# A change to a kernel

A Trainium2 kernel in Tile. Each change is traced through the code before it is run; then its result is given, and at the end why.

## The inputs

From the reference program:

~~~python
D_MODEL = 1024
BATCH = 1
SEQ = 512
DEPTH = 2
DEC_BATCH = 1
DEC_SEQ = 1024
PAST_LEN = 128
CONV_WIDTH = D_MODEL // 2
CONV_GROUPS = 8
CONV_K = 31
FOURIER_WIDTH = D_MODEL // 2
FOURIER_GROUPS = 4
FOURIER_GROUP_DIM = FOURIER_WIDTH // FOURIER_GROUPS
SHORT_WIDTH = D_MODEL
SHORT_GROUPS = 16
SHORT_K = 3
EPS = 1e-6
N_EVEN = (DEPTH + 1) // 2
N_ODD = DEPTH // 2
IN_EVEN = 2 * CONV_WIDTH + FOURIER_WIDTH + CONV_WIDTH + FOURIER_WIDTH
IN_ODD = 4 * SHORT_WIDTH
MIX_EVEN = CONV_WIDTH + FOURIER_WIDTH
kernel_name = "hybrid_conformer_fnet_shortconv_encoder"
_drawn_inputs = setup_inputs
def setup_inputs(seed: int = 0) -> dict:
    key = jax.random.key(seed)
    ks = jax.random.split(key, 20)
    f32 = jnp.float32
    nrm = lambda k, shape, scale: jax.random.normal(k, shape, f32) * scale
    return {
        "x_prompt": nrm(ks[0], (BATCH, SEQ, D_MODEL), 1.0),
        "x_sample": nrm(ks[1], (DEC_BATCH, DEC_SEQ, D_MODEL), 1.0),
        "ev_norm": 1.0 + nrm(ks[2], (N_EVEN, D_MODEL), 0.02),
        "ev_w_in": nrm(ks[3], (N_EVEN, D_MODEL, IN_EVEN), D_MODEL ** -0.5),
        "ev_conv_w": nrm(ks[4], (N_EVEN, CONV_K, CONV_WIDTH), CONV_K ** -0.5),
        "ev_conv_b": nrm(ks[5], (N_EVEN, CONV_WIDTH), 0.02),
        "ev_ln_g": 1.0 + nrm(ks[6], (N_EVEN, CONV_WIDTH), 0.02),
        "ev_ln_b": nrm(ks[7], (N_EVEN, CONV_WIDTH), 0.02),
        "ev_w_four": nrm(ks[8], (N_EVEN, FOURIER_GROUPS, FOURIER_GROUP_DIM, FOURIER_GROUP_DIM), FOURIER_GROUP_DIM ** -0.5),
        "ev_w_out": nrm(ks[9], (N_EVEN, MIX_EVEN, D_MODEL), MIX_EVEN ** -0.5),
        "od_norm": 1.0 + nrm(ks[10], (N_ODD, D_MODEL), 0.02),
        "od_w_in": nrm(ks[11], (N_ODD, D_MODEL, IN_ODD), D_MODEL ** -0.5),
        "od_conv_w": nrm(ks[12], (N_ODD, SHORT_K, SHORT_WIDTH), SHORT_K ** -0.5),
        "od_conv_b": nrm(ks[13], (N_ODD, SHORT_WIDTH), 0.02),
        "od_w_out": nrm(ks[14], (N_ODD, SHORT_WIDTH, D_MODEL), SHORT_WIDTH ** -0.5),
        "final_norm": 1.0 + nrm(ks[15], (D_MODEL,), 0.02),
    }
def setup_inputs(seed=0):
    import zlib
    import numpy as np
    out = dict(_drawn_inputs(seed))
    spreads = {}
    factors = {'ev_norm': 3.976,
     'ev_conv_b': 4.745,
     'ev_ln_g': 7.57,
     'ev_ln_b': 8.0,
     'od_norm': 3.038,
     'od_conv_b': 24.499,
     'final_norm': 8.178}
    for name, (base, spread) in spreads.items():
        noise = np.random.default_rng([zlib.crc32(name.encode()), seed]).standard_normal(out[name].shape)
        drawn = base * np.exp(spread * noise) if base else spread * noise
        out[name] = __import__('jax').numpy.asarray(drawn.astype(out[name].dtype))
    for name, factor in factors.items():
        out[name] = (out[name] * factor).astype(out[name].dtype)
    return out
~~~

## The kernel

This version passes the check below.

~~~python
import math
from contextlib import ExitStack
import concourse.bass as bass
import concourse.tile as tile
from concourse import mybir
from concourse._compat import with_exitstack
F32 = mybir.dt.float32
F32R = mybir.dt.float32r
I32 = mybir.dt.int32
AF = mybir.ActivationFunctionType
ALU = mybir.AluOpType
P = 128
CH = 512
HF = 256
D = 1024
KD = D // P
EPS = 1e-6
CK = 31
HALO = (CK - 1) // 2
MAGIC = 0x5F3759DF
PC_CW = 0
PC_CB = PC_CW + 4 * CK
PC_LG = PC_CB + 4
PC_LB = PC_LG + 4
PC_N1 = PC_LB + 4
PC_N2 = PC_N1 + 8
PC_N3 = PC_N2 + 8
PC_SW = PC_N3 + 8
PC_SB = PC_SW + 24
PC_END = PC_SB + 8
CC_ID = 0
CC_DFT = P
CC_ALT = CC_DFT + 4 * P
CC_ALP = CC_ALT + HF
CC_END = CC_ALP + 2
class Seq:
    def __init__(self, tag, length, x, out):
        self.tag = tag
        self.T = length
        self.nc = length // CH
        self.x = x
        self.out = out
        self.parts = self.nc
        self.a = []
        self.az = [[None] * 4 for _ in range(self.nc)]
        self.y1 = [[None] * KD for _ in range(self.nc)]
        self.y2 = [[None] * KD for _ in range(self.nc)]
        self.x1 = [[None] * KD for _ in range(self.nc)]
        self.sm2 = [None] * self.nc
@with_exitstack
def encoder(ctx: ExitStack, tc: tile.TileContext, xp, xs, w1, w1o, w2, w2o, wf4, par, cst, dft, outp, outs):
    nc = tc.nc
    BUFS = {"H": 32, "F": 16, "X": 8, "AZ": 4, "T": 8, "ld": 5}
    cpool = ctx.enter_context(tc.tile_pool(name="cpool", bufs=1))
    pool = ctx.enter_context(tc.tile_pool(name="pool", bufs=1))
    psum = ctx.enter_context(tc.tile_pool(name="psum", bufs=1, space=bass.MemoryType.PSUM))
    dram = ctx.enter_context(tc.tile_pool(name="dram", bufs=1, space=bass.MemoryType.DRAM))
    uid = [0]
    def nm(s):
        uid[0] += 1
        return f"{s}_{uid[0]}"
    def pg(tag, s, dt=F32):
        return pool.tile([P, CH], dt, name=nm(s), tag=tag, bufs=BUFS[tag])
    def dp(s, width):
        return pool.tile([P, width], F32, name=nm(s), tag="dp", bufs=4)
    def sm(s, width=4, dt=F32):
        return pool.tile([P, width], dt, name=nm(s), tag="sm", bufs=12)
    def ps(s):
        return psum.tile([P, CH], F32, name=nm(s), tag="mm", bufs=4)
    def ps_st(s, width=CH):
        return psum.tile([P, width], F32, name=nm(s), tag="st", bufs=2)
    S = Seq("s", 1024, xs, outs)
    Q = Seq("p", 512, xp, outp)
    par_sb = cpool.tile([P, PC_END], F32, name="par_sb")
    cst_sb = cpool.tile([P, CC_END], F32, name="cst_sb")
    ones = cpool.tile([P, P], F32, name="ones")
    lnmean = cpool.tile([P, P], F32, name="lnmean")
    nyq = cpool.tile([P, 2], F32R, name="nyq")
    ident = cst_sb[:, CC_ID:CC_ID + P]
    alt = cst_sb[:, CC_ALT:CC_ALT + HF]
    def col(i):
        return par_sb[:, i:i + 1]
    def tt(out, a, b, op):
        nc.vector.tensor_tensor(out=out, in0=a, in1=b, op=op)
    def split(src, tag, s):
        hi = pg(tag, s + "h", F32R)
        lo = pg(tag, s + "l", F32R)
        nc.scalar.copy(hi, src)
        tt(lo, src, hi.bitcast(F32), ALU.subtract)
        return hi, lo
    def load_w(src, m):
        wf = pool.tile([P, KD * P], F32, name=nm("wf"), tag="wf", bufs=2)
        wh = pool.tile([P, KD * P], F32R, name=nm("wh"), tag="wh", bufs=2)
        wl = pool.tile([P, KD * P], F32R, name=nm("wl"), tag="wl", bufs=2)
        nc.sync.dma_start(wf, src[m])
        nc.scalar.copy(wh, wf)
        nc.gpsimd.tensor_tensor(out=wl, in0=wf, in1=wh.bitcast(F32), op=ALU.subtract)
        return wh, wl
    def project(s, w, act, k_major=False):
        out = ps(s)
        wh, wl = w
        if k_major:
            order = [(a, b, k) for k in range(KD) for a, b in ((wh, 0), (wh, 1), (wl, 0))]
        else:
            order = [(a, b, k) for a, b in ((wh, 0), (wh, 1), (wl, 0)) for k in range(KD)]
        for n, (a, b, k) in enumerate(order):
            nc.tensor.matmul(out, a[:, k * P:(k + 1) * P], act[k][b], start=(n == 0), stop=(n == 3 * KD - 1))
        return out
    def inv_sqrt(v):
        y, t, sh = sm("y"), sm("t"), sm("sh", 4, I32)
        nc.vector.tensor_scalar(out=sh, in0=v.bitcast(I32), scalar1=1, scalar2=None,
                                op0=ALU.logical_shift_right)
        nc.vector.tensor_scalar(out=y.bitcast(I32), in0=sh, scalar1=-1.0, scalar2=float(MAGIC),
                                op0=ALU.mult, op1=ALU.add)
        for _ in range(3):
            tt(t, y, y, ALU.mult)
            tt(t, t, v, ALU.mult)
            nc.vector.tensor_scalar(out=t, in0=t, scalar1=-0.5, scalar2=1.5, op0=ALU.mult, op1=ALU.add)
            tt(y, y, t, ALU.mult)
        return y
    def rstd_bcast(acc, n):
        with tc.high_priority():
            cs = ps_st("cs", 4)
            for b in range(4):
                nc.tensor.matmul(cs[:, b:b + 1], acc[:, b * P:(b + 1) * P], ones[:, 0:1], start=True, stop=True)
            v = sm("v")
            nc.vector.tensor_scalar(out=v, in0=cs, scalar1=1.0 / n, scalar2=EPS, op0=ALU.mult, op1=ALU.add)
            y = inv_sqrt(v)
            dg = pool.tile([P, CH], F32, name=nm("dg"), tag="dg", bufs=1)
            for b in range(4):
                nc.vector.tensor_scalar(out=dg[:, b * P:(b + 1) * P], in0=ident, scalar1=y[:, b:b + 1],
                                        scalar2=None, op0=ALU.mult)
            r = ps_st("r")
            nc.tensor.matmul(r, ones, dg, start=True, stop=True)
        return r
    class SqSum:
        def __init__(self):
            self.acc = None
        def add(self, x):
            if self.acc is None:
                self.acc = pool.tile([P, CH], F32, name=nm("acc"), tag="acc", bufs=2)
                nc.scalar.activation(self.acc, x, AF.Square)
            else:
                sq = pg("T", "sq")
                nc.scalar.activation(sq, x, AF.Square)
                tt(self.acc, self.acc, sq, ALU.add)
    def norm_apply(xt, r, gcol):
        res = []
        for k in range(KD):
            h = pg("T", "n")
            nc.vector.scalar_tensor_tensor(out=h, in0=xt[k], scalar=col(gcol + k), in1=r,
                                           op0=ALU.mult, op1=ALU.mult)
            res.append(split(h, "H", "n"))
        return res
    def norm_in(seq, c, tag):
        xt = []
        acc = SqSum()
        for k in range(KD):
            x = pg(tag, "x")
            nc.sync.dma_start(x, seq.x[k, c])
            xt.append(x)
            acc.add(x)
        return norm_apply(xt, rstd_bcast(acc.acc, D), PC_N1)
    def l1_glu(seq, h):
        for j in range(4):
            if seq is S:
                a = dp("a", seq.T + 2 * HALO)
            else:
                a = pool.tile([P, seq.T + 2 * HALO], F32, name=nm("ap"), tag="ap", bufs=4)
            nc.vector.memset(a[:, 0:HALO], 0.0)
            nc.vector.memset(a[:, HALO + seq.T:], 0.0)
            wg = load_w(w1, 4 + j)
            sig = []
            for c in range(seq.nc):
                pq = project("glu", wg, h[c])
                t = pg("T", "sig")
                nc.scalar.activation(t, pq, AF.Sigmoid)
                sig.append(t)
            wv = load_w(w1, j)
            for c in range(seq.nc):
                pq = project("val", wv, h[c])
                tt(a[:, HALO + c * CH:HALO + (c + 1) * CH], pq, sig[c], ALU.mult)
            seq.a.append(a)
    def fold(lo, rev, e, o):
        tt(e, rev, lo, ALU.add)
        tt(o, lo, rev, ALU.subtract)
    def l1_fin(seq, h):
        seq.fold = []
        seq.mid = pool.tile([P, 8], F32, name=nm("mid"), tag="mid" + seq.tag, bufs=1)
        for g in range(4):
            w = load_w(w1, 8 + g)
            mid = seq.mid[:, 2 * g:2 * g + 2]
            if seq is S:
                pa = project("fa", w, h[0])
                lo = pg("T", "xa")
                nc.scalar.copy(lo, pa)
                pb = project("fb", w, h[1])
                e, o = pg("T", "e"), pg("T", "o")
                fold(lo[:, 1:], pb[:, CH - 1:0:-1], e[:, 1:], o[:, 1:])
                ec, es = pg("F", "ec"), pg("F", "es")
                fold(e[:, 1:HF], e[:, CH - 1:HF:-1], ec[:, 1:HF], ec[:, HF + 1:])
                fold(o[:, 1:HF], o[:, CH - 1:HF:-1], es[:, HF + 1:], es[:, 1:HF])
                tt(ec[:, 0:1], pb[:, 0:1], lo[:, 0:1], ALU.add)
                tt(ec[:, HF:HF + 1], lo[:, 0:1], pb[:, 0:1], ALU.subtract)
                nc.gpsimd.memset(es[:, 0:HF + 1:HF], 0.0)
                nc.scalar.copy(mid[:, 0:1], e[:, HF:HF + 1])
                nc.scalar.copy(mid[:, 1:2], o[:, HF:HF + 1])
                seq.fold.append((ec, es))
            else:
                pa = project("fa", w, h[0])
                lo = pg("T", "xa")
                nc.scalar.copy(lo[:, 0:HF + 1], pa[:, 0:HF + 1])
                eo = pg("X", "eo")
                fold(lo[:, 1:HF], pa[:, CH - 1:HF:-1], eo[:, 1:HF], eo[:, HF + 1:])
                nc.scalar.copy(eo[:, 0:1], lo[:, 0:1])
                nc.gpsimd.memset(eo[:, HF:HF + 1], 0.0)
                nc.scalar.copy(mid[:, 0:1], lo[:, HF:HF + 1])
                seq.fold.append((eo[:, 0:HF], eo[:, HF:]))
    def l1_az(seq, h, c, js):
        for j in js:
            w = load_w(w1, 12 + j)
            pq = project("az", w, h[c])
            t = pg("F" if seq is S else "AZ", "az")
            nc.scalar.activation(t, pq, AF.Silu)
            seq.az[c][j] = t
    def fourier(seq):
        base = CC_DFT + (0 if seq is S else 2 * P)
        np_ = seq.parts
        tab = {}
        for part in range(np_):
            for q in range(2):
                t = ld("tb", dft[2 * part + q])
                tab[q, part] = split(t, "X", "tb")
        wf4_sb = ld("w4", wf4)
        wcs = []
        for q in range(2):
            pw = ps_st("wcs")
            nc.tensor.matmul(pw, cst_sb[:, base + q * P:base + (q + 1) * P], wf4_sb, start=True, stop=True)
            t = pg("AZ", "wcs")
            nc.scalar.copy(t, pw)
            wcs.append(t)
        pz = ps_st("zm", 8)
        for g in range(4):
            for i in range(np_):
                nc.tensor.matmul(pz[:, 2 * g + i:2 * g + i + 1], wcs[i][:, g * P:(g + 1) * P],
                                 seq.mid[:, 2 * g + i:2 * g + i + 1], start=True, stop=True)
        zm = pool.tile([P, 8], F32, name=nm("zm"), tag="zm", bufs=1)
        for i in range(np_):
            nc.vector.tensor_copy(zm[:, i:8:2], pz[:, i:8:2])
        for g in range(4):
            z = []
            for q in range(2):
                pq = ps_st("z")
                src = seq.fold[g][q]
                for st in range(2 * np_):
                    sl = slice(st * P, (st + 1) * P)
                    nc.tensor.matmul(pq[:, sl], src[:, sl], wcs[q][:, g * P:(g + 1) * P], start=True, stop=True)
                hi, lo = pg("T", "zh", F32R), pg("T", "zl", F32R)
                wd = np_ * HF
                nc.scalar.copy(hi[:, 0:wd], pq[:, 0:wd])
                tt(lo[:, 0:wd], pq[:, 0:wd], hi[:, 0:wd].bitcast(F32), ALU.subtract)
                z.append((hi, lo))
            pr = []
            for q in range(2):
                pq = ps("pq")
                for part in range(np_):
                    n = 0
                    for st in range(2):
                        zs = slice((2 * part + st) * P, (2 * part + st + 1) * P)
                        ts = slice(st * HF, (st + 1) * HF)
                        th, tl = tab[q, part]
                        for a, b in ((z[q][0], th), (z[q][0], tl), (z[q][1], th)):
                            nc.tensor.matmul(pq[:, part * HF:(part + 1) * HF], a[:, zs], b[:, ts],
                                             start=(n == 0), stop=(n == 5))
                            n += 1
                pr.append(pq)
            pn = ps_st("nq", 2)
            n = 0
            for st in range(2):
                for a in z[0]:
                    nc.tensor.matmul(pn, a[:, st * P:(st + 1) * P], nyq, start=(n == 0), stop=(n == 3))
                    n += 1
            mx = pg("T", "mx")
            nc.vector.scalar_tensor_tensor(out=mx[:, 0:HF], in0=alt, scalar=zm[:, 2 * g:2 * g + 1],
                                           in1=pr[0][:, 0:HF], op0=ALU.mult, op1=ALU.add)
            if seq is S:
                fl, fh = pg("F", "fl"), pg("F", "fh")
                nc.vector.scalar_tensor_tensor(out=mx[:, HF:], in0=alt, scalar=zm[:, 2 * g + 1:2 * g + 2],
                                               in1=pr[1][:, HF:], op0=ALU.mult, op1=ALU.add)
                tt(fl[:, 0:CH:2], mx[:, 0:HF], pr[1][:, 0:HF], ALU.subtract)
                tt(fh[:, CH - 2:0:-2], mx[:, 1:HF], pr[1][:, 1:HF], ALU.add)
                tt(fl[:, 1:CH:2], pr[0][:, HF:], mx[:, HF:], ALU.subtract)
                tt(fh[:, CH - 1:0:-2], pr[0][:, HF:], mx[:, HF:], ALU.add)
                top = fh[:, 0:1]
                fs = [fl, fh]
            else:
                f = pg("X", "f")
                tt(f[:, 0:HF], mx[:, 0:HF], pr[1][:, 0:HF], ALU.subtract)
                tt(f[:, CH - 1:HF:-1], mx[:, 1:HF], pr[1][:, 1:HF], ALU.add)
                top = f[:, HF:HF + 1]
                fs = [f]
            nc.vector.tensor_scalar(out=top, in0=pn[:, 0:1], scalar1=zm[:, 2 * g:2 * g + 1], scalar2=None,
                                    op0=ALU.add)
            for c in range(seq.nc):
                seq.y1[c][4 + g] = fs[c]
    def l1_fz(seq, h):
        for g in range(4):
            w = load_w(w1, 16 + g)
            for c in range(seq.nc):
                pq = project("fz", w, h[c])
                t = pg("T", "fz")
                nc.scalar.activation(t, pq, AF.Silu)
                f = seq.y1[c][4 + g]
                tt(f, f, t, ALU.mult)
    def conv31(seq):
        for j in range(4):
            a = seq.a[j]
            acc = psum.tile([P, seq.T], F32, name=nm("cv"), tag="cv", bufs=1)
            w0 = PC_CW + j * CK
            nc.vector.tensor_scalar(out=acc, in0=a[:, 0:seq.T], scalar1=col(w0), scalar2=col(PC_CB + j),
                                    op0=ALU.mult, op1=ALU.add)
            for t in range(1, CK):
                nc.vector.scalar_tensor_tensor(out=acc, in0=a[:, t:t + seq.T], scalar=col(w0 + t), in1=acc,
                                               op0=ALU.mult, op1=ALU.add)
            nc.scalar.copy(a[:, 0:seq.T], acc)
    def layer_norm(seq, c):
        v = [seq.a[j][:, c * CH:(c + 1) * CH] for j in range(4)]
        t = pg("T", "ls")
        tt(t, v[0], v[1], ALU.add)
        tt(t, t, v[2], ALU.add)
        tt(t, t, v[3], ALU.add)
        with tc.high_priority():
            mu = ps_st("mu")
            nc.tensor.matmul(mu, lnmean, t, start=True, stop=True)
        acc = SqSum()
        for j in range(4):
            tt(v[j], v[j], mu, ALU.subtract)
            acc.add(v[j])
        r = rstd_bcast(acc.acc, 512)
        for j in range(4):
            tt(v[j], v[j], r, ALU.mult)
            nc.scalar.activation(v[j], v[j], AF.Silu, bias=col(PC_LB + j), scale=col(PC_LG + j))
            tt(v[j], v[j], seq.az[c][j], ALU.mult)
            seq.y1[c][j] = v[j]
    def l1_out(seq, c):
        act = [None] * KD
        for k in (4, 5, 6, 7, 0, 1, 2, 3):
            act[k] = split(seq.y1[c][k], "H", "y")
        acc = seq.sm2[c] = SqSum()
        for m in range(KD):
            w = load_w(w1o, m)
            xr = ld("xr", seq.x[m, c])
            pq = project("o1", w, act, m == 0)
            x1 = pg("T", "x1")
            tt(x1, pq, xr, ALU.add)
            sp = dram.tile([P, CH], F32, name=nm("x1d"), tag=f"x1d{seq.tag}{c}{m}", bufs=1)
            nc.sync.dma_start(sp, x1)
            seq.x1[c][m] = sp
            acc.add(x1)
    def norm_mid(seq, c):
        r = rstd_bcast(seq.sm2[c].acc, D)
        return norm_apply([ld("x1r", seq.x1[c][k]) for k in range(KD)], r, PC_N2)
    def l2_in(seq, h, j, skew=False):
        T = seq.T
        cs = range(seq.nc)
        w0 = PC_SW + 3 * j
        def tile_of(s, width):
            if seq is S:
                return dp(s, width)
            return pool.tile([P, width], F32, name=nm(s), tag="ap", bufs=4)
        tp = tile_of("tp", T + 2)
        nc.vector.memset(tp[:, 0:1], 0.0)
        nc.vector.memset(tp[:, T + 1:T + 2], 0.0)
        u = {}
        def do_u(w, c):
            pq = project("u", w, h[c])
            u[c] = pg("T", "u")
            nc.scalar.copy(u[c], pq)
        def do_c(w, c):
            pq = project("c", w, h[c])
            tt(tp[:, 1 + c * CH:1 + (c + 1) * CH], pq, u[c], ALU.mult)
        wu = load_w(w2, j)
        wc = load_w(w2, 16 + j)
        if skew:
            for c in cs:
                do_u(wu, c)
                do_c(wc, c)
        else:
            for c in cs:
                do_u(wu, c)
            for c in cs:
                do_c(wc, c)
        v = tile_of("v", T)
        nc.vector.tensor_scalar(out=v, in0=tp[:, 0:T], scalar1=col(w0), scalar2=col(PC_SB + j),
                                op0=ALU.mult, op1=ALU.add)
        for t in range(1, 3):
            nc.vector.scalar_tensor_tensor(out=v, in0=tp[:, t:t + T], scalar=col(w0 + t), in1=v,
                                           op0=ALU.mult, op1=ALU.add)
        wz = load_w(w2, 24 + j)
        for c in cs:
            pq = project("z", wz, h[c])
            t = pg("T", "z")
            nc.scalar.activation(t, pq, AF.Silu)
            vs = v[:, c * CH:(c + 1) * CH]
            tt(vs, vs, t, ALU.mult)
        wb = load_w(w2, 8 + j)
        for c in cs:
            pq = project("b", wb, h[c])
            y = pg("F", "y2")
            tt(y, pq, v[:, c * CH:(c + 1) * CH], ALU.mult)
            seq.y2[c][j] = y
    def l2_out(seq, c):
        act = [split(seq.y2[c][k], "H", "ys") for k in range(KD)]
        acc = SqSum()
        xt = []
        for m in range(KD):
            w = load_w(w2o, m)
            xr = ld("xr2", seq.x1[c][m])
            pq = project("o2", w, act, m == 0)
            x2 = pg("X", "x2")
            tt(x2, pq, xr, ALU.add)
            acc.add(x2)
            xt.append(x2)
        r = rstd_bcast(acc.acc, D)
        for m in range(KD):
            o = pg("T", "o")
            nc.vector.scalar_tensor_tensor(out=o, in0=xt[m], scalar=col(PC_N3 + m), in1=r,
                                           op0=ALU.mult, op1=ALU.mult)
            nc.sync.dma_start(seq.out[m, c], o)
    def ld(s, src):
        t = pg("ld", s)
        nc.sync.dma_start(t, src)
        return t
    nc.vector.memset(ones, 1.0)
    nc.vector.memset(lnmean, 1.0 / 512.0)
    nc.sync.dma_start(par_sb, par)
    nc.sync.dma_start(cst_sb, cst)
    nc.scalar.copy(nyq, cst_sb[:, CC_ALP:CC_ALP + 2])
    hs = [norm_in(S, 0, "F"), norm_in(S, 1, "F")]
    l1_glu(S, hs)
    l1_fin(S, hs)
    fourier(S)
    l1_fz(S, hs)
    l1_az(S, hs, 0, range(4))
    hq = [norm_in(Q, 0, "X")]
    l1_az(S, hs, 1, range(4))
    l1_glu(Q, hq)
    l1_fin(Q, hq)
    fourier(Q)
    l1_fz(Q, hq)
    l1_az(Q, hq, 0, range(4))
    conv31(S)
    layer_norm(S, 0)
    l1_out(S, 0)
    layer_norm(S, 1)
    l1_out(S, 1)
    gs = [norm_mid(S, 0), norm_mid(S, 1)]
    for j in range(8):
        l2_in(S, gs, j, j == 0)
    conv31(Q)
    layer_norm(Q, 0)
    l1_out(Q, 0)
    l2_out(S, 0)
    l2_out(S, 1)
    gq = [norm_mid(Q, 0)]
    for j in range(8):
        l2_in(Q, gq, j)
    l2_out(Q, 0)
def kernel(**inputs):
    import numpy as np
    import concourse.bacc as bacc
    from concourse.bass_utils import run_bass_kernel_spmd
    f32 = np.float32
    def acts(x):
        t = x.shape[1]
        return np.ascontiguousarray(x[0].T.reshape(KD, P, t // CH, CH).transpose(0, 2, 1, 3))
    def weight(w):
        m = w.shape[1] // P
        return np.ascontiguousarray(w.reshape(KD, P, m, P).transpose(2, 1, 0, 3).reshape(m, P, KD * P))
    def chan(v):
        n, c = v.shape
        return v.reshape(n, c // P, P).transpose(2, 1, 0).reshape(P, -1)
    g = {k: np.asarray(v) for k, v in inputs.items()}
    par = np.ascontiguousarray(np.concatenate([
        chan(g["ev_conv_w"][0]), chan(g["ev_conv_b"]), chan(g["ev_ln_g"]), chan(g["ev_ln_b"]),
        chan(g["ev_norm"]), chan(g["od_norm"]), chan(g["final_norm"][None]),
        chan(g["od_conv_w"][0]), chan(g["od_conv_b"])], axis=1))
    i = np.arange(P)
    ph = 2 * np.pi * ((i[:, None] * i[None]) % P) / P
    alt = 1.0 - 2.0 * (np.arange(HF) % 2)
    cols = [np.eye(P)]
    for n in (1024, 512):
        sc = 1.0 / math.sqrt(n * P)
        cols += [np.cos(ph) * sc, np.sin(ph) * sc]
    cols += [np.broadcast_to(alt, (P, HF)), np.repeat(alt[:P, None], 2, axis=1)]
    cst = np.ascontiguousarray(np.concatenate(cols, axis=1).astype(f32))
    n = np.arange(HF)
    tabs = []
    for odd in range(2):
        th = 2 * np.pi * ((n[:, None] * (2 * n[None] + odd)) % 1024) / 1024
        tabs += [np.cos(th), np.sin(th)]
    dft = np.stack(tabs).astype(f32).reshape(4, 2, P, HF).transpose(0, 2, 1, 3).reshape(4, P, CH)
    dft = np.ascontiguousarray(dft)
    arrays = {
        "xp": acts(g["x_prompt"]), "xs": acts(g["x_sample"]),
        "w1": weight(g["ev_w_in"][0]), "w1o": weight(g["ev_w_out"][0]),
        "w2": weight(g["od_w_in"][0]), "w2o": weight(g["od_w_out"][0]),
        "wf4": np.ascontiguousarray(g["ev_w_four"][0].transpose(1, 0, 2).reshape(P, 4 * P)),
        "par": par, "cst": cst, "dft": dft,
    }
    nc = bacc.Bacc("TRN2", target_bir_lowering=False, num_devices=1)
    args = [nc.dram_tensor(k, a.shape, mybir.dt.from_np(a.dtype), kind="ExternalInput").ap() for k, a in arrays.items()]
    for k, c in (("yp", 1), ("ys", 2)):
        args.append(nc.dram_tensor(k, (KD, c, P, CH), F32, kind="ExternalOutput").ap())
    with tile.TileContext(nc) as tc:
        encoder(tc, *args)
    r = run_bass_kernel_spmd(nc, [arrays], core_ids=[0])
    out = []
    for k, c in (("yp", 1), ("ys", 2)):
        y = np.asarray(r.results[0][k])
        out.append(np.ascontiguousarray(y.transpose(0, 2, 1, 3).reshape(D, c * CH).T)[None])
    return tuple(out)
~~~

## The check

Each version is built for the chip and then run in the instruction-level simulator with its race detector on. The run must end, and the outputs must be finite and agree with the reference within bounds. A version can fail by a data race, a semaphore race, a deadlock, NaN or inf, wrong values, a read of memory that it has not written, or a refusal by the build. The simulator fills memory that was never written with NaN and refuses most reads of bytes that still belong to an earlier tile. Tile gives a tile its slot at its first write; tiles of one tag take their slots in the order in which the code first writes them, while other ready work may be reordered; a deadlock over slots is found when the kernel is built. The race detector takes semaphore waits and drains, with what follows from them, as order. Queue order serves between TensorE's matmuls and transposes, except in the row-tile case below; on another engine it does not order a compute instruction's write after an earlier compute instruction's read, whatever the distance. It also counts as data races, when nothing orders them, two engines on one PSUM bank and 32-partition quadrant, reads included; two matmuls from different row tiles of one tiling mode into one bank and quadrant; and two Pool instructions in which different Q7 cores both read or both write the same 16 partitions, the cores being counted from each operand's start partition. A wait on an engine's compute instruction covers its earlier compute instructions. Most reads of SBUF or PSUM bytes last written under another tensor's name are refused, padding included.

## Change 1, to the kernel above

~~~diff
--- before.py
+++ after.py
@@ -47,10 +47,11 @@
         self.y2 = [[None] * KD for _ in range(self.nc)]
         self.x1 = [[None] * KD for _ in range(self.nc)]
         self.sm2 = [None] * self.nc
+        self.r = None
 @with_exitstack
 def encoder(ctx: ExitStack, tc: tile.TileContext, xp, xs, w1, w1o, w2, w2o, wf4, par, cst, dft, outp, outs):
     nc = tc.nc
-    BUFS = {"H": 32, "F": 16, "X": 8, "AZ": 4, "T": 8, "ld": 5}
+    BUFS = {"H": 32, "F": 16, "FQ": 8, "T": 6, "SQ": 3, "ld": 4, "acc": 2}
     cpool = ctx.enter_context(tc.tile_pool(name="cpool", bufs=1))
     pool = ctx.enter_context(tc.tile_pool(name="pool", bufs=1))
     psum = ctx.enter_context(tc.tile_pool(name="psum", bufs=1, space=bass.MemoryType.PSUM))
@@ -90,8 +91,8 @@
         return hi, lo
     def load_w(src, m):
         wf = pool.tile([P, KD * P], F32, name=nm("wf"), tag="wf", bufs=2)
-        wh = pool.tile([P, KD * P], F32R, name=nm("wh"), tag="wh", bufs=2)
-        wl = pool.tile([P, KD * P], F32R, name=nm("wl"), tag="wl", bufs=2)
+        wh = pool.tile([P, KD * P], F32R, name=nm("wh"), tag="wh", bufs=3)
+        wl = pool.tile([P, KD * P], F32R, name=nm("wl"), tag="wl", bufs=3)
         nc.sync.dma_start(wf, src[m])
         nc.scalar.copy(wh, wf)
         nc.gpsimd.tensor_tensor(out=wl, in0=wf, in1=wh.bitcast(F32), op=ALU.subtract)
@@ -114,9 +115,8 @@
                                 op0=ALU.mult, op1=ALU.add)
         for _ in range(3):
             tt(t, y, y, ALU.mult)
-            tt(t, t, v, ALU.mult)
-            nc.vector.tensor_scalar(out=t, in0=t, scalar1=-0.5, scalar2=1.5, op0=ALU.mult, op1=ALU.add)
-            tt(y, y, t, ALU.mult)
+            nc.vector.scalar_tensor_tensor(out=t, in0=t, scalar=-0.5, in1=v, op0=ALU.mult, op1=ALU.mult)
+            nc.vector.scalar_tensor_tensor(out=y, in0=t, scalar=1.5, in1=y, op0=ALU.add, op1=ALU.mult)
         return y
     def rstd_bcast(acc, n):
         with tc.high_priority():
@@ -126,7 +126,7 @@
             v = sm("v")
             nc.vector.tensor_scalar(out=v, in0=cs, scalar1=1.0 / n, scalar2=EPS, op0=ALU.mult, op1=ALU.add)
             y = inv_sqrt(v)
-            dg = pool.tile([P, CH], F32, name=nm("dg"), tag="dg", bufs=1)
+            dg = pg("SQ", "dg")
             for b in range(4):
                 nc.vector.tensor_scalar(out=dg[:, b * P:(b + 1) * P], in0=ident, scalar1=y[:, b:b + 1],
                                         scalar2=None, op0=ALU.mult)
@@ -138,30 +138,60 @@
             self.acc = None
         def add(self, x):
             if self.acc is None:
-                self.acc = pool.tile([P, CH], F32, name=nm("acc"), tag="acc", bufs=2)
+                self.acc = pg("acc", "acc")
                 nc.scalar.activation(self.acc, x, AF.Square)
             else:
-                sq = pg("T", "sq")
+                sq = pg("SQ", "sq")
                 nc.scalar.activation(sq, x, AF.Square)
                 tt(self.acc, self.acc, sq, ALU.add)
     def norm_apply(xt, r, gcol):
         res = []
         for k in range(KD):
-            h = pg("T", "n")
-            nc.vector.scalar_tensor_tensor(out=h, in0=xt[k], scalar=col(gcol + k), in1=r,
+            nc.vector.scalar_tensor_tensor(out=xt[k], in0=xt[k], scalar=col(gcol + k), in1=r,
                                            op0=ALU.mult, op1=ALU.mult)
-            res.append(split(h, "H", "n"))
+            res.append(split(xt[k], "H", "n"))
         return res
-    def norm_in(seq, c, tag):
+    def load_x(seq, c):
         xt = []
-        acc = SqSum()
         for k in range(KD):
-            x = pg(tag, "x")
+            x = pg("F", "x")
             nc.sync.dma_start(x, seq.x[k, c])
             xt.append(x)
+        return xt
+    def norm_in(seq, c):
+        xt = load_x(seq, c)
+        acc = SqSum()
+        for x in xt:
             acc.add(x)
         return norm_apply(xt, rstd_bcast(acc.acc, D), PC_N1)
-    def l1_glu(seq, h):
+    def norm_late(seq, c):
+        xt = load_x(seq, c)
+        res = []
+        for k in range(KD):
+            hi, lo = pg("H", "rh", F32R), pg("H", "rl", F32R)
+            nc.scalar.activation(hi, xt[k], AF.Copy, scale=col(PC_N1 + k))
+            nc.vector.scalar_tensor_tensor(out=lo, in0=xt[k], scalar=col(PC_N1 + k), in1=hi.bitcast(F32),
+                                           op0=ALU.mult, op1=ALU.subtract)
+            res.append((hi, lo))
+        return xt, res
+    def norm_late_r(seq, xt):
+        acc = SqSum()
+        for x in xt:
+            acc.add(x)
+        r = rstd_bcast(acc.acc, D)
+        seq.r = pool.tile([P, CH], F32, name="rq", tag="rq", bufs=1)
+        nc.scalar.copy(seq.r, r)
+    first = [4]
+    def kmaj():
+        first[0] -= 1
+        return first[0] >= 0
+    def act_scaled(seq, t, pq, func):
+        if seq.r is not None:
+            tt(t, pq, seq.r, ALU.mult)
+            nc.scalar.activation(t, t, func)
+        else:
+            nc.scalar.activation(t, pq, func)
+    def l1_glu(seq, h, skew=False):
         for j in range(4):
             if seq is S:
                 a = dp("a", seq.T + 2 * HALO)
@@ -170,16 +200,27 @@
             nc.vector.memset(a[:, 0:HALO], 0.0)
             nc.vector.memset(a[:, HALO + seq.T:], 0.0)
             wg = load_w(w1, 4 + j)
-            sig = []
-            for c in range(seq.nc):
-                pq = project("glu", wg, h[c])
-                t = pg("T", "sig")
-                nc.scalar.activation(t, pq, AF.Sigmoid)
-                sig.append(t)
-            wv = load_w(w1, j)
-            for c in range(seq.nc):
-                pq = project("val", wv, h[c])
+            sig = [None] * seq.nc
+            def do_glu(c):
+                pq = project("glu", wg, h[c], kmaj())
+                t = sig[c] = pg("T", "sig")
+                act_scaled(seq, t, pq, AF.Sigmoid)
+                if seq.r is not None:
+                    tt(t, t, seq.r, ALU.mult)
+            def do_val(c):
+                pq = project("val", wv, h[c], kmaj())
                 tt(a[:, HALO + c * CH:HALO + (c + 1) * CH], pq, sig[c], ALU.mult)
+            if skew and j == 0:
+                wv = load_w(w1, j)
+                for c in range(seq.nc):
+                    do_glu(c)
+                    do_val(c)
+            else:
+                for c in range(seq.nc):
+                    do_glu(c)
+                wv = load_w(w1, j)
+                for c in range(seq.nc):
+                    do_val(c)
             seq.a.append(a)
     def fold(lo, rev, e, o):
         tt(e, rev, lo, ALU.add)
@@ -209,9 +250,9 @@
             else:
                 pa = project("fa", w, h[0])
                 lo = pg("T", "xa")
-                nc.scalar.copy(lo[:, 0:HF + 1], pa[:, 0:HF + 1])
-                eo = pg("X", "eo")
-                fold(lo[:, 1:HF], pa[:, CH - 1:HF:-1], eo[:, 1:HF], eo[:, HF + 1:])
+                tt(lo, pa, seq.r, ALU.mult)
+                eo = pg("FQ", "eo")
+                fold(lo[:, 1:HF], lo[:, CH - 1:HF:-1], eo[:, 1:HF], eo[:, HF + 1:])
                 nc.scalar.copy(eo[:, 0:1], lo[:, 0:1])
                 nc.gpsimd.memset(eo[:, HF:HF + 1], 0.0)
                 nc.scalar.copy(mid[:, 0:1], lo[:, HF:HF + 1])
@@ -220,8 +261,8 @@
         for j in js:
             w = load_w(w1, 12 + j)
             pq = project("az", w, h[c])
-            t = pg("F" if seq is S else "AZ", "az")
-            nc.scalar.activation(t, pq, AF.Silu)
+            t = pg("F" if seq is S else "FQ", "az")
+            act_scaled(seq, t, pq, AF.Silu)
             seq.az[c][j] = t
     def fourier(seq):
         base = CC_DFT + (0 if seq is S else 2 * P)
@@ -230,13 +271,13 @@
         for part in range(np_):
             for q in range(2):
                 t = ld("tb", dft[2 * part + q])
-                tab[q, part] = split(t, "X", "tb")
+                tab[q, part] = split(t, "F", "tb")
         wf4_sb = ld("w4", wf4)
         wcs = []
         for q in range(2):
             pw = ps_st("wcs")
             nc.tensor.matmul(pw, cst_sb[:, base + q * P:base + (q + 1) * P], wf4_sb, start=True, stop=True)
-            t = pg("AZ", "wcs")
+            t = pg("T", "wcs")
             nc.scalar.copy(t, pw)
             wcs.append(t)
         pz = ps_st("zm", 8)
@@ -280,7 +321,7 @@
                 for a in z[0]:
                     nc.tensor.matmul(pn, a[:, st * P:(st + 1) * P], nyq, start=(n == 0), stop=(n == 3))
                     n += 1
-            mx = pg("T", "mx")
+            mx = pg("SQ", "mx")
             nc.vector.scalar_tensor_tensor(out=mx[:, 0:HF], in0=alt, scalar=zm[:, 2 * g:2 * g + 1],
                                            in1=pr[0][:, 0:HF], op0=ALU.mult, op1=ALU.add)
             if seq is S:
@@ -294,7 +335,7 @@
                 top = fh[:, 0:1]
                 fs = [fl, fh]
             else:
-                f = pg("X", "f")
+                f = pg("FQ", "f")
                 tt(f[:, 0:HF], mx[:, 0:HF], pr[1][:, 0:HF], ALU.subtract)
                 tt(f[:, CH - 1:HF:-1], mx[:, 1:HF], pr[1][:, 1:HF], ALU.add)
                 top = f[:, HF:HF + 1]
@@ -303,15 +344,14 @@
                                     op0=ALU.add)
             for c in range(seq.nc):
                 seq.y1[c][4 + g] = fs[c]
-    def l1_fz(seq, h):
+    def l1_fz(seq, h, c):
         for g in range(4):
             w = load_w(w1, 16 + g)
-            for c in range(seq.nc):
-                pq = project("fz", w, h[c])
-                t = pg("T", "fz")
-                nc.scalar.activation(t, pq, AF.Silu)
-                f = seq.y1[c][4 + g]
-                tt(f, f, t, ALU.mult)
+            pq = project("fz", w, h[c])
+            t = pg("T", "fz")
+            act_scaled(seq, t, pq, AF.Silu)
+            f = seq.y1[c][4 + g]
+            tt(f, f, t, ALU.mult)
     def conv31(seq):
         for j in range(4):
             a = seq.a[j]
@@ -325,7 +365,7 @@
             nc.scalar.copy(a[:, 0:seq.T], acc)
     def layer_norm(seq, c):
         v = [seq.a[j][:, c * CH:(c + 1) * CH] for j in range(4)]
-        t = pg("T", "ls")
+        t = pg("SQ", "ls")
         tt(t, v[0], v[1], ALU.add)
         tt(t, t, v[2], ALU.add)
         tt(t, t, v[3], ALU.add)
@@ -351,7 +391,7 @@
             w = load_w(w1o, m)
             xr = ld("xr", seq.x[m, c])
             pq = project("o1", w, act, m == 0)
-            x1 = pg("T", "x1")
+            x1 = xr
             tt(x1, pq, xr, ALU.add)
             sp = dram.tile([P, CH], F32, name=nm("x1d"), tag=f"x1d{seq.tag}{c}{m}", bufs=1)
             nc.sync.dma_start(sp, x1)
@@ -406,24 +446,24 @@
         wb = load_w(w2, 8 + j)
         for c in cs:
             pq = project("b", wb, h[c])
-            y = pg("F", "y2")
+            y = pg("F" if seq is S else "FQ", "y2")
             tt(y, pq, v[:, c * CH:(c + 1) * CH], ALU.mult)
             seq.y2[c][j] = y
     def l2_out(seq, c):
-        act = [split(seq.y2[c][k], "H", "ys") for k in range(KD)]
+        act = [split(seq.y2[c][k], "H" if seq is S else "F", "ys") for k in range(KD)]
         acc = SqSum()
         xt = []
         for m in range(KD):
             w = load_w(w2o, m)
             xr = ld("xr2", seq.x1[c][m])
             pq = project("o2", w, act, m == 0)
-            x2 = pg("X", "x2")
+            x2 = pg("F" if seq is S else "FQ", "x2")
             tt(x2, pq, xr, ALU.add)
             acc.add(x2)
             xt.append(x2)
         r = rstd_bcast(acc.acc, D)
         for m in range(KD):
-            o = pg("T", "o")
+            o = xt[m]
             nc.vector.scalar_tensor_tensor(out=o, in0=xt[m], scalar=col(PC_N3 + m), in1=r,
                                            op0=ALU.mult, op1=ALU.mult)
             nc.sync.dma_start(seq.out[m, c], o)
@@ -436,36 +476,40 @@
     nc.sync.dma_start(par_sb, par)
     nc.sync.dma_start(cst_sb, cst)
     nc.scalar.copy(nyq, cst_sb[:, CC_ALP:CC_ALP + 2])
-    hs = [norm_in(S, 0, "F"), norm_in(S, 1, "F")]
-    l1_glu(S, hs)
-    l1_fin(S, hs)
-    fourier(S)
-    l1_fz(S, hs)
-    l1_az(S, hs, 0, range(4))
-    hq = [norm_in(Q, 0, "X")]
-    l1_az(S, hs, 1, range(4))
+    xq, hq = norm_late(Q, 0)
+    norm_late_r(Q, xq)
+    hq = [hq]
     l1_glu(Q, hq)
+    hs = [norm_in(S, 0)]
     l1_fin(Q, hq)
     fourier(Q)
-    l1_fz(Q, hq)
+    l1_fz(Q, hq, 0)
     l1_az(Q, hq, 0, range(4))
-    conv31(S)
-    layer_norm(S, 0)
-    l1_out(S, 0)
-    layer_norm(S, 1)
-    l1_out(S, 1)
-    gs = [norm_mid(S, 0), norm_mid(S, 1)]
-    for j in range(8):
-        l2_in(S, gs, j, j == 0)
+    hs.append(norm_in(S, 1))
+    l1_glu(S, hs, True)
+    l1_fin(S, hs)
     conv31(Q)
     layer_norm(Q, 0)
+    fourier(S)
+    l1_fz(S, hs, 0)
+    l1_az(S, hs, 0, range(4))
+    l1_fz(S, hs, 1)
     l1_out(Q, 0)
-    l2_out(S, 0)
-    l2_out(S, 1)
+    l1_az(S, hs, 1, range(4))
     gq = [norm_mid(Q, 0)]
     for j in range(8):
         l2_in(Q, gq, j)
+    conv31(S)
+    layer_norm(S, 0)
+    layer_norm(S, 1)
+    l1_out(S, 0)
+    l1_out(S, 1)
     l2_out(Q, 0)
+    gs = [norm_mid(S, 0), norm_mid(S, 1)]
+    for j in range(8):
+        l2_in(S, gs, j)
+    l2_out(S, 0)
+    l2_out(S, 1)
 def kernel(**inputs):
     import numpy as np
     import concourse.bacc as bacc
~~~

### Trace

1. The hunks, in order.
- `Seq.r = None`: a new field.
- `BUFS`: tags X and AZ go; FQ 8, SQ 3 and acc 2 come; T drops from 8 to 6, ld from 5 to 4.
- `load_w`: wh and wl get 3 slots.
- `inv_sqrt`: the Newton step becomes two `scalar_tensor_tensor`.
- `dg` and `sq` move to SQ; acc goes through `pg`.
- `norm_apply` works in place; `load_x` uses F; new `norm_late`, `norm_late_r`, tile `rq`, `kmaj`, `act_scaled`.
- `l1_glu`: optional skew, scaling by `seq.r`.
- `l1_fin` for Q: `lo` is scaled over the full width, `eo` moves to FQ.
- `l1_az`: Q's `az` moves to FQ.
- `fourier`: tables to F, `wcs` to T, `mx` to SQ, Q's `f` to FQ.
- `l1_fz` runs per chunk; `ls` moves to SQ; `x1 = xr`.
- Q's `y2` and `x2` move to FQ, Q's `ys` split to F; `o = xt[m]`.
- The call order now starts with Q.

2. SBUF space per partition, in KiB. Pages are 2 KiB: H 64, F 32, FQ 16, T 12, SQ 6, ld 8, acc 4, rq 2, total 144. Before: H 64, F 32, X 16, AZ 8, T 16, ld 10, acc 4, dg 2, total 152. wh and wl add 4 each, 8 in all. The total is unchanged, and no PSUM tag changes, so space does not refuse the build.

3. Arithmetic. The Newton step gives t = (y·y·−0.5)·v, then y = (t + 1.5)·y, the same value as before. In `norm_late`, hi + lo = x·gain. The factor r depends on the token only, so it commutes with the projection over features. `act_scaled` applies it before the activation. In `do_glu`, `tt(t, t, seq.r, ALU.mult)` folds the r of the value branch into `sig`. Each `tt(t, pq, seq.r, ...)` has one PSUM input, because `rq` is in SBUF, written by `nc.scalar.copy(seq.r, r)` before any reader. `tt(lo, pa, seq.r, ALU.mult)` writes all 512 columns, so `lo[:, CH - 1:HF:-1]` is written data. Values hold here.

4. Tag FQ for Q's first layer, 8 slots. `l1_fin` takes 4 `eo`, `fourier(Q)` takes 4 `f`: 8 tiles. `az` takes 4 more after the `eo` tiles are released by the `z` matmuls. That fits.

5. Tag T in `fourier`, 6 slots. Two `wcs` stay live through all g. Each g takes `zh`, `zl` for two q: 4 tiles, total 6. The next g needs those four released; their last readers are the `pq` and `pn` matmuls, which need no T slot, and `mx` now lives in SQ. This closes for T taken alone.

6. Tag F up to `fourier(S)`, 16 slots. `xq` takes 8, released after `norm_late_r`. `norm_in(S, 0)` takes 8, released by the splits into H (16 for `hq`, 16 for `hs[0]`, exactly 32). `fourier(Q)` takes 2 tables × 2 = 4, released at its end. `norm_in(S, 1)` takes 8, and its H splits wait for `hq`, whose last readers are in `l1_az(Q, ...)`, earlier in the code. These close.

7. Tag F in `l1_fin(S)` and `fourier(S)`. Does moving the tables into F leave a slot for the outputs?
- `ec, es = pg("F", "ec"), pg("F", "es")` runs for g = 0..3: 8 tiles, F count 8.
- `tab[q, part] = split(t, "F", "tb")` runs for 2 parts × 2 q, two tiles each: 8 tiles, F count 16. They are written before any `fl`, and `th, tl = tab[q, part]` is read for every g up to 3.
- `fl, fh = pg("F", "fl"), pg("F", "fh")` needs two slots per g.
- At g = 0, `src = seq.fold[g][q]` is read only by the `z` matmuls. After them `ec0` and `es0` are released, and `fl0`, `fh0` take those slots. The count stays 16. The same exchange holds at g = 1, 2 and 3. At the end the tables release 8, leaving 8 live. This closes with no spare slot.

8. Tag F afterwards. `l1_az(S, hs, 0, ...)` adds 4 (12), `l1_az(S, hs, 1, ...)` adds 4 (16). `layer_norm(S, 0)` and `layer_norm(S, 1)` release 8 `az`. `l1_out(S, 0)` releases `fl`, `l1_out(S, 1)` releases `fh`. `l2_out(Q, 0)` then splits 16 tiles into F, which is empty. `l2_in(S)` takes 16 `y2`. `l2_out(S, 0)` splits 8 of them into H and reuses the slots for `x2`; chunk 1 does likewise. F fits throughout.

9. Tag H in the new order. Does `l1_out(Q, 0)` find slots? It stands after `l1_fz(S, hs, 1)` and before `l1_az(S, hs, 1, ...)`. H holds `hs[0]` and `hs[1]`. The last reader of `hs[0]` is `l1_az(S, hs, 0, ...)`, earlier, so 16 slots free for Q's `y` splits. `norm_mid(Q, 0)` takes 16 after those or `hs[1]` go. During `l1_out(S, 0)` and `l1_out(S, 1)`, 32 are used after `gq` is released. `gs` takes 32 after both. In `l2_out(S, 0)`, `gs` is released by `l2_in`. H closes at exactly 32.

10. FQ in the second layer. Q's `f` are released in `l1_out(Q, 0)` and `az` in `layer_norm(Q, 0)`. `y2` takes 8, released by the F splits, then `x2` takes 8. This fits.

11. Tag ld, 4 slots. `norm_mid` lists 8 loads, but each is released by its in-place scale and split, which need only `r` and H. `r` comes from `seq.sm2[c].acc`, complete before. In `l1_out`, `x1 = xr` is released after the store and the square. In `fourier(S)`, four `tb` are released by their splits before `w4` needs a slot; step 7 shows F has 8 free then.

12. Tag acc, 2 slots. `sm2` of S chunks 0 and 1 is taken in `l1_out(S, 0)` and `l1_out(S, 1)`: `acc = seq.sm2[c] = SqSum()`, 2 live. They are read in `norm_mid(S, 0)` and `norm_mid(S, 1)`, which stand after `l2_out(Q, 0)`. That call opens a third: `acc = SqSum()` and `acc.add(x2)` at m = 0. Can the third wait for a release? The first is released by the `cs` matmuls of `rstd_bcast` in `norm_mid(S, 0)`. `cs = ps_st("cs", 4)` has tag "st", and tiles of one tag are first written in code order. Q's `cs` in `l2_out(Q, 0)` is written earlier in the code and reads Q's acc. So Q's acc waits on a slot, the slot waits on S's `cs`, S's `cs` waits behind Q's `cs`, and Q's `cs` waits on Q's acc. In the passing order both `norm_mid(S, ·)` followed `l1_out(S, 1)` directly. The cycle is closed on every schedule.

13. Remaining tags. `wh` with 3 slots covers the skew's two live weights. `ap` holds Q's four `a` until `l1_out(Q, 0)`, before `l2_in(Q)`. `dp` holds S's four `a` until `l1_out(S, 1)`, before `l2_in(S)`. SQ tiles are short-lived.

14. Weighing. Space, values and the tags F, H, T and FQ close, several with no spare slot. The acc cycle of step 12 follows from slot counts and tag order alone, and a slot deadlock is found at build, before any run-time fault could appear. The forecast is a deadlock reported at build.

Verdict before the run: it deadlocks (chance of passing: 7 in 100).

### Result

The version deadlocked.

~~~text
DeadlockException: Deadlock detected!
Tile acc_1004_5623 (needed by I-5624, InstActivation from kernel.py::142) is waiting for a slot of tag 'acc' of pool 'pool' (bufs=2); all of that tag's slots are held by acc_860_4938, acc_932_5281.
Tile sq_1032_5774 (needed by I-5775, InstActivation from kernel.py::145) is waiting for a slot of tag 'SQ' of pool 'pool' (bufs=3); all of that tag's slots are held by sq_1011_5660, sq_1018_5698, sq_1025_5736.
Tile wh_1145_6291 (needed by I-6294, InstTensorCopy from kernel.py::97) is waiting for a slot of tag 'wh' of pool 'pool' (bufs=3); all of that tag's slots are held by wh_1125_6107, wh_1128_6113, wh_1138_6229.
Tile x1r_1072_5971 (needed by I-5972, InstDMACopy from kernel.py::472) is waiting for a slot of tag 'ld' of pool 'pool' (bufs=4); all of that tag's slots are held by x1r_1068_5963, x1r_1069_5965, x1r_1070_5967, x1r_1071_5969.
Tile wf_1155_6359 (needed by I-6362, InstDMACopy from kernel.py::96) is waiting for a slot of tag 'wf' of pool 'pool' (bufs=2); all of that tag's slots are held by wf_1144_6290, wf_1152_6353.
If the tiles on a line above must be live at the same time, raise bufs= for their tag or give some of them another tag.
  line 559, in kernel: with tile.TileContext(nc) as tc:
~~~

## Trying a fix

Step 12 found it: `acc_860_4938` and `acc_932_5281` are the two S sums, and `acc_1004_5623` is the Q sum in `l2_out(Q, 0)`. The `SQ`, `ld`, `wh` and `wf` lines follow from it. Both `norm_mid(S, ·)` calls must precede that sum; a third slot costs scarce SBUF.

~~~diff
--- before.py
+++ after.py
@@ -505,6 +505,6 @@
     l1_out(S, 0)
     l1_out(S, 1)
+    gs = [norm_mid(S, 0), norm_mid(S, 1)]
     l2_out(Q, 0)
-    gs = [norm_mid(S, 0), norm_mid(S, 1)]
     for j in range(8):
         l2_in(S, gs, j)
~~~

The `cs` of both S chunks now stands before that of Q on tag `st`, so both sums are released without waiting for Q. `gs` fills H with 32 tiles after the `y` splits go, while the Q splits use 16 empty F slots before any S `y2`. No byte is added. The remaining risk is a run-time fault that the build deadlock hid, such as a race or the scaled `AF.Copy`. Chance of passing: 84 in 100.

The patched version passed the check.

The run confirms that the new order removes the deadlock and that nothing behind it fails the check; it was not run on a chip. The patch cures the fault and gives up the place of `l2_out(Q, 0)` ahead of S's `norm_mid` calls. The try's "Both `norm_mid(S, ·)` calls must precede that sum" is too strong: by the slot count, `norm_mid(S, 0)` alone frees the one slot needed, an order that no run tested.

## Why change 1 failed

The check's statement decides the case: tiles of one tag are first written in the order in which the code writes them. It holds for the PSUM tag `st` as for `acc`, so high priority in `rstd_bcast` cannot bring S's `cs` ahead of Q's. Before the change, the two `norm_mid(S, ·)` calls released both sums before another `SqSum` opened.

On a chip. The build stops while the instructions are being ordered, so no program exists and nothing reaches a chip.

The trace in hindsight. Step 12 decided it, and its forecast of a deadlock at build holds. Its use of tag order to close the loop rests on the check's stated rule, since the message prints the slot waits but not the wait of one `cs` behind the other. The pass of the patched version, which changes nothing but that order, bears the step out.

To carry over. When calls are reordered in a Tile kernel, list for each small tag the tiles held across calls (such as `seq.sm2`) and check whether those tiles and the ones that a call placed between their write and their reader takes come to more than `bufs`. Then follow the release through the code order of every tag it passes, PSUM tags included.
